# Per-stream semaphore bundle of the expert pipeline rewritten as a class, with unused semaphores, an import and a parameter removed

A Trainium2 kernel in raw Bass, reviewed for correctness before it was run.

## The reference

~~~python
import jax, jax.numpy as jnp
from jax import lax
import numpy as np
D_MODEL = 2048
BATCH = 1
SEQ = 256
DEPTH = 2
CHUNK = 64
Q_BLOCK = 128
MLA_HEADS = 8
MLA_Q_RANK = 512
MLA_KV_RANK = 512
MLA_NOPE = 128
MLA_ROPE = 64
MLA_V = 128
ROPE_THETA = 10000.0
GLA_HEADS = 4
GLA_DK = 128
GLA_DV = 256
GLA_GATE_RANK = 16
GLA_GATE_NORM = 16.0
SGU_BLOCK = 128
SGU_DFF = 2 * D_MODEL
SGU_HALF = SGU_DFF // 2
SGU_GROUPS = 16
SGU_GROUP_DIM = SGU_HALF // SGU_GROUPS
N_EXPERTS = 16
N_GROUPS = 4
EXPERTS_PER_GROUP = N_EXPERTS // N_GROUPS
GROUP_SCORE_K = 2
TOP_K = 2
D_EXPERT = 512
ALPHA = (2.0 * DEPTH) ** 0.25
BETA = (8.0 * DEPTH) ** -0.25
EPS = 1e-6
N_EVEN = (DEPTH + 1) // 2
N_ODD = DEPTH // 2
EVEN_WIDTHS = (MLA_Q_RANK, MLA_KV_RANK, MLA_ROPE,
               GLA_HEADS * GLA_DK, GLA_HEADS * GLA_DK, GLA_HEADS * GLA_DV,
               GLA_GATE_RANK, GLA_HEADS * GLA_DV)
EVEN_SPLITS = tuple(int(c) for c in np.cumsum(EVEN_WIDTHS)[:-1])
EVEN_IN = int(sum(EVEN_WIDTHS))
MIX_WIDTH = MLA_HEADS * MLA_V + GLA_HEADS * GLA_DV
kernel_name = "hybrid_mla_gla_gmlp_groupmoe_deepnorm"
def layer_norm(x, g, b):
    xf = x.astype(jnp.float32)
    mu = jnp.mean(xf, -1, keepdims=True)
    var = jnp.mean(jnp.square(xf - mu), -1, keepdims=True)
    return ((xf - mu) * lax.rsqrt(var + EPS) * g + b).astype(x.dtype)
def rms_norm(x, g):
    xf = x.astype(jnp.float32)
    return (xf * lax.rsqrt(jnp.mean(jnp.square(xf), -1, keepdims=True) + EPS) * g).astype(x.dtype)
def rope_tables(positions):
    inv = 1.0 / (ROPE_THETA ** (jnp.arange(0, MLA_ROPE, 2, dtype=jnp.float32) / MLA_ROPE))
    ang = positions.astype(jnp.float32)[..., None] * inv
    return jnp.cos(ang), jnp.sin(ang)
def apply_rope(x, cos, sin):
    x1, x2 = jnp.split(x.astype(jnp.float32), 2, axis=-1)
    return jnp.concatenate([x1 * cos - x2 * sin, x2 * cos + x1 * sin], -1).astype(x.dtype)
def mla(c_q, c_kv, k_rope, g_q, g_kv, w_uq, w_ukv, cos, sin):
    B, S, _ = c_q.shape
    q = jnp.einsum('bsr,rhd->bshd', rms_norm(c_q, g_q), w_uq)
    q_nope = q[..., :MLA_NOPE]
    q_rot = apply_rope(q[..., MLA_NOPE:], cos[:, :, None], sin[:, :, None])
    kv = jnp.einsum('bsr,rhd->bshd', rms_norm(c_kv, g_kv), w_ukv)
    k_nope, v = kv[..., :MLA_NOPE], kv[..., MLA_NOPE:]
    k_rot = apply_rope(k_rope, cos, sin)
    scale = (MLA_NOPE + MLA_ROPE) ** -0.5
    n_blk = S // Q_BLOCK
    qn = q_nope.reshape(B, n_blk, Q_BLOCK, MLA_HEADS, MLA_NOPE).transpose(1, 0, 2, 3, 4)
    qr = q_rot.reshape(B, n_blk, Q_BLOCK, MLA_HEADS, MLA_ROPE).transpose(1, 0, 2, 3, 4)
    key_chunk = jnp.arange(S) // CHUNK
    def block(args):
        i, qn_b, qr_b = args
        s = (jnp.einsum('bqhd,bkhd->bhqk', qn_b, k_nope)
             + jnp.einsum('bqhd,bkd->bhqk', qr_b, k_rot)).astype(jnp.float32) * scale
        q_chunk = (i * Q_BLOCK + jnp.arange(Q_BLOCK)) // CHUNK
        mask = key_chunk[None, :] <= q_chunk[:, None]
        p = jax.nn.softmax(jnp.where(mask, s, -jnp.inf), axis=-1).astype(v.dtype)
        return jnp.einsum('bhqk,bkhd->bqhd', p, v)
    o = lax.map(block, (jnp.arange(n_blk), qn, qr))
    return o.transpose(1, 0, 2, 3, 4).reshape(B, S, MLA_HEADS * MLA_V)
def gla(q, k, v, gate_lr, g_out, w_gk2, b_gk2, g_norm):
    B, S, _ = q.shape
    nc = S // CHUNK
    log_g = jax.nn.log_sigmoid((gate_lr @ w_gk2 + b_gk2).astype(jnp.float32)) / GLA_GATE_NORM
    qh = q.astype(jnp.float32).reshape(B, nc, CHUNK, GLA_HEADS, GLA_DK) * GLA_DK ** -0.5
    kh = k.astype(jnp.float32).reshape(B, nc, CHUNK, GLA_HEADS, GLA_DK)
    vh = v.astype(jnp.float32).reshape(B, nc, CHUNK, GLA_HEADS, GLA_DV)
    cum = jnp.cumsum(log_g.reshape(B, nc, CHUNK, GLA_HEADS, GLA_DK), axis=2)
    cum_end = cum[:, :, -1]
    k_dec = kh * jnp.exp(cum_end[:, :, None] - cum)
    upd = jnp.einsum('bclhk,bclhv->bchkv', k_dec, vh)
    decay = jnp.exp(cum_end)
    def step(state, inp):
        d, u = inp
        state = d[..., None] * state + u
        return state, state
    init = jnp.zeros((B, GLA_HEADS, GLA_DK, GLA_DV), jnp.float32)
    _, states = lax.scan(step, init, (decay.transpose(1, 0, 2, 3), upd.transpose(1, 0, 2, 3, 4)))
    o = jnp.einsum('bclhk,cbhkv->bclhv', qh, states)
    o = o.reshape(B, S, GLA_HEADS, GLA_DV).astype(q.dtype)
    o = rms_norm(o, g_norm) * jax.nn.silu(g_out.reshape(B, S, GLA_HEADS, GLA_DV))
    return o.reshape(B, S, GLA_HEADS * GLA_DV)
def spatial_gating(h, ln_g, ln_b, w_s, b_s):
    B, S, _ = h.shape
    u, v = h[..., :SGU_HALF], h[..., SGU_HALF:]
    v = layer_norm(v, ln_g, ln_b)
    nb = S // SGU_BLOCK
    vb = v.reshape(B, nb, SGU_BLOCK, SGU_GROUPS, SGU_GROUP_DIM)
    pos_chunk = jnp.arange(SGU_BLOCK) // CHUNK
    mask = pos_chunk[None, :] <= pos_chunk[:, None]
    w = jnp.where(mask[None], w_s, jnp.zeros_like(w_s))
    mixed = jnp.einsum('gij,bnjgc->bnigc', w, vb) + b_s.T[None, None, :, :, None]
    return u * mixed.reshape(B, S, SGU_HALF)
def grouped_moe(x, router_w, router_b, w_gate, w_up, w_down):
    B, S, D = x.shape
    t = x.reshape(B * S, D)
    scores = jax.nn.sigmoid((t @ router_w).astype(jnp.float32))
    biased = scores + router_b.astype(jnp.float32)
    grp = biased.reshape(-1, N_GROUPS, EXPERTS_PER_GROUP)
    grp_score = lax.top_k(grp, GROUP_SCORE_K)[0].sum(-1)
    best = jnp.argmax(grp_score, axis=-1)
    in_grp = jnp.repeat(jax.nn.one_hot(best, N_GROUPS, dtype=jnp.bool_), EXPERTS_PER_GROUP, axis=-1)
    _, idx = lax.top_k(jnp.where(in_grp, biased, -jnp.inf), TOP_K)
    gate = jnp.take_along_axis(scores, idx, axis=1)
    gate = gate / jnp.sum(gate, -1, keepdims=True)
    combine = jnp.einsum('tk,tke->te', gate, jax.nn.one_hot(idx, N_EXPERTS, dtype=jnp.float32)).astype(t.dtype)
    y = jnp.zeros_like(t)
    for e in range(N_EXPERTS):
        h = jax.nn.silu(t @ w_gate[e]) * (t @ w_up[e])
        y = y + combine[:, e:e + 1] * (h @ w_down[e])
    return y.reshape(B, S, D)
def setup_inputs(seed: int = 0) -> dict:
    key = jax.random.key(seed)
    ks = iter(jax.random.split(key, 32))
    nrm = lambda shape, s: jax.random.normal(next(ks), shape, jnp.float32) * s
    gain = lambda shape: 1.0 + nrm(shape, 0.02)
    offset = jax.random.randint(next(ks), (BATCH, 1), 0, 1024, jnp.int32) * CHUNK
    return {
        "x": nrm((BATCH, SEQ, D_MODEL), 1.0),
        "positions": offset + jnp.arange(SEQ, dtype=jnp.int32)[None, :],
        "ev_w_in": nrm((N_EVEN, D_MODEL, EVEN_IN), D_MODEL ** -0.5),
        "ev_q_norm": gain((N_EVEN, MLA_Q_RANK)),
        "ev_kv_norm": gain((N_EVEN, MLA_KV_RANK)),
        "ev_w_uq": nrm((N_EVEN, MLA_Q_RANK, MLA_HEADS, MLA_NOPE + MLA_ROPE), MLA_Q_RANK ** -0.5),
        "ev_w_ukv": nrm((N_EVEN, MLA_KV_RANK, MLA_HEADS, MLA_NOPE + MLA_V), MLA_KV_RANK ** -0.5),
        "ev_w_gk2": nrm((N_EVEN, GLA_GATE_RANK, GLA_HEADS * GLA_DK), GLA_GATE_RANK ** -0.5),
        "ev_b_gk2": nrm((N_EVEN, GLA_HEADS * GLA_DK), 0.1),
        "ev_gla_norm": gain((N_EVEN, GLA_DV)),
        "ev_w_out": nrm((N_EVEN, MIX_WIDTH, D_MODEL), MIX_WIDTH ** -0.5 * BETA),
        "od_w_in": nrm((N_ODD, D_MODEL, SGU_DFF), D_MODEL ** -0.5),
        "od_sgu_ln_g": gain((N_ODD, SGU_HALF)),
        "od_sgu_ln_b": nrm((N_ODD, SGU_HALF), 0.02),
        "od_w_s": nrm((N_ODD, SGU_GROUPS, SGU_BLOCK, SGU_BLOCK), SGU_BLOCK ** -0.5),
        "od_b_s": gain((N_ODD, SGU_GROUPS, SGU_BLOCK)),
        "od_w_out": nrm((N_ODD, SGU_HALF, D_MODEL), SGU_HALF ** -0.5 * BETA),
        "ln_mix_g": gain((DEPTH, D_MODEL)),
        "ln_mix_b": nrm((DEPTH, D_MODEL), 0.02),
        "ln_ffn_g": gain((DEPTH, D_MODEL)),
        "ln_ffn_b": nrm((DEPTH, D_MODEL), 0.02),
        "router_w": nrm((D_MODEL, N_EXPERTS), D_MODEL ** -0.5),
        "router_b": nrm((N_EXPERTS,), 0.01),
        "moe_w_gate": nrm((DEPTH, N_EXPERTS, D_MODEL, D_EXPERT), D_MODEL ** -0.5),
        "moe_w_up": nrm((DEPTH, N_EXPERTS, D_MODEL, D_EXPERT), D_MODEL ** -0.5),
        "moe_w_down": nrm((DEPTH, N_EXPERTS, D_EXPERT, D_MODEL), D_EXPERT ** -0.5 * BETA),
    }
def reference(x, positions, ev_w_in, ev_q_norm, ev_kv_norm, ev_w_uq, ev_w_ukv, ev_w_gk2,
              ev_b_gk2, ev_gla_norm, ev_w_out, od_w_in, od_sgu_ln_g, od_sgu_ln_b, od_w_s,
              od_b_s, od_w_out, ln_mix_g, ln_mix_b, ln_ffn_g, ln_ffn_b, router_w, router_b,
              moe_w_gate, moe_w_up, moe_w_down):
    cos, sin = rope_tables(positions)
    for i in range(DEPTH):
        j = i // 2
        if i % 2 == 0:
            h = x @ ev_w_in[j]
            c_q, c_kv, k_r, g_q, g_k, g_v, g_lr, g_o = jnp.split(h, EVEN_SPLITS, axis=-1)
            o_a = mla(c_q, c_kv, k_r, ev_q_norm[j], ev_kv_norm[j], ev_w_uq[j], ev_w_ukv[j], cos, sin)
            o_b = gla(g_q, g_k, g_v, g_lr, g_o, ev_w_gk2[j], ev_b_gk2[j], ev_gla_norm[j])
            mix = jnp.concatenate([o_a, o_b], axis=-1) @ ev_w_out[j]
        else:
            h = jax.nn.gelu(x @ od_w_in[j])
            mix = spatial_gating(h, od_sgu_ln_g[j], od_sgu_ln_b[j], od_w_s[j], od_b_s[j]) @ od_w_out[j]
        x = layer_norm(ALPHA * x + mix, ln_mix_g[i], ln_mix_b[i])
        ffn = grouped_moe(x, router_w, router_b, moe_w_gate[i], moe_w_up[i], moe_w_down[i])
        x = layer_norm(ALPHA * x + ffn, ln_ffn_g[i], ln_ffn_b[i])
    return x
_drawn_inputs = setup_inputs
def setup_inputs(seed=0):
    import zlib
    import numpy as np
    out = dict(_drawn_inputs(seed))
    spreads = {}
    factors = {'ev_q_norm': 8.0,
     'ev_kv_norm': 8.0,
     'ev_gla_norm': 8.0,
     'od_sgu_ln_g': 8.0,
     'od_sgu_ln_b': 16.099,
     'od_b_s': 18.724}
    for name, (base, spread) in spreads.items():
        noise = np.random.default_rng([zlib.crc32(name.encode()), seed]).standard_normal(out[name].shape)
        drawn = base * np.exp(spread * noise) if base else spread * noise
        out[name] = __import__('jax').numpy.asarray(drawn.astype(out[name].dtype))
    for name, factor in factors.items():
        out[name] = (out[name] * factor).astype(out[name].dtype)
    return out
~~~

## The kernel before

This version passed the check below.

Parts that the change does not touch are left out, as marked.

~~~python
from contextlib import ExitStack
from types import SimpleNamespace
import numpy as np
import concourse.bass as bass
from concourse import mybir
ALU = mybir.AluOpType
ACT = mybir.ActivationFunctionType
AX_X = mybir.AxisListType.X
F32 = mybir.dt.float32
F32R = mybir.dt.float32r
I32 = mybir.dt.int32
P = 128
D = 2048
SEQ = 256
TT = SEQ // P
KT = D // P
NB = 512
NBLK = D // NB
DEPTH = 2
CHUNK = 64
HEADS, NOPE, ROPE, VD = 8, 128, 64, 128
HALF = ROPE // 2
RANK = 512
GH, GDK, GDV, GRANK = 4, 128, 256, 16
W_IN = 4176
CQ, CKV, KR, GQ, GK, GV, LR, GO = 0, 512, 1024, 1088, 1600, 2112, 3136, 3152
GROUPS = 16
NEXP, NGRP, EPG, DEXP = 16, 4, 4, 512
CAP = 128
ALPHA = (2.0 * DEPTH) ** 0.25
EPS = 1e-6
BIG = 3.0e38
FAR = 4096.0
C2PI_A, C2PI_B = 6.28125, 0.0019350051879882812
C2PI_C = 2 * np.pi - C2PI_A - C2PI_B
PI_IN = 3.1415925
ROUND = 12582912.0
IN0_FULL = 8
SB_IN0, SB_OUT0 = 0, 9
SB_MOE0 = SB_OUT0 + NBLK
SB_IN1 = SB_MOE0 + 3 * NEXP
SB_OUT1 = SB_IN1 + 8
SB_MOE1 = SB_OUT1 + NBLK
N_ATT_BLOCKS = 2
T_IN0, T_OUT0, T_R0, T_IN1, T_OUT1, T_R1 = range(0, 48, 8)
def land_block(sb):
    return sb + (N_ATT_BLOCKS if sb >= SB_OUT0 else 0)
CONST = {}
# ... lines 49 to 53 left out
CW = _at
# ... lines 55 to 72 left out
FILLS = (
# ... lines 74 to 88 left out
FILL_AT = {(n, i): k for k, (n, i, _) in enumerate(FILLS)}
EMPTIED = {}
# ... lines 91 to 93 left out
def build(nc, A, out):
    with ExitStack() as ctx:
        def sem(name):
            return ctx.enter_context(nc.semaphore(name))
# ... lines 98 to 109 left out
        X = sb("X", [P, TT, D])
# ... lines 111 to 132 left out
        H = sb("H", [P, TT, W_IN], offset=b_at)
# ... lines 134 to 143 left out
        o = [split_at]
        def over(name, shape, where=o):
            t = sb(name, shape, offset=where[0])
            where[0] += 4 * int(np.prod(shape[1:]))
# ... lines 148 to 179 left out
        hT_hi = moe_buf("hT_hi", [P, 4, CAP], F32R)
        hT_lo = moe_buf("hT_lo", [P, 4, CAP], F32R)
        hid = moe_buf("hid", [P, DEXP])
        gsil = moe_buf("gsil", [P, DEXP])
        y_hi = moe_buf("y_hi", [P, 2, NB], F32R)
        y_lo = moe_buf("y_lo", [P, 2, NB], F32R)
        place_r = moe_buf("place_r", [P, TT, CAP], F32R)
        place = moe_buf("place", [P, TT, CAP])
        placeT = moe_buf("placeT", [P, SEQ], F32R)
        route = moe_buf("route", [P, 16, TT, NEXP])
        rank = moe_buf("rank", [P, TT, NEXP])
        comb = moe_buf("comb", [P, TT, NEXP])
        cur = moe_buf("cur", [P, 3, TT])
        rt_hi = sb("rt_hi", [P, 2, 4, P], F32R, offset=b_at)
        rt_lo = sb("rt_lo", [P, 2, 4, P], F32R, offset=b_at + 4096)
        o4 = [b_at]
        UV = over("UV", [P, TT, 2 * D], o4)
        U, V = UV[:, :, 0:D], UV[:, :, D:2 * D]
        ws = over("ws", [P, GROUPS, P], o4)
        bs = over("bs", [GROUPS, P], o4)
        bsT = over("bsT", [P, GROUPS], o4)
        wsT = sb("wsT", [P, GROUPS, P], offset=t_at)
        end = max(st_at + 400, o3[0], o4[0])
        assert base + end <= nc.sbuf_usable_end, (base + end, nc.sbuf_usable_end)
        stats = small[:, 0:TT * 4 * 6].rearrange("p (a n s) -> p a n s", a=TT, n=4)
        meanvar = small[:, 48:52].rearrange("p (a s) -> p a s", a=TT)
        inv_var = small[:, 52:54]
        rstd = small[:, 54:56]
        shift = small[:, 56:58]
        bank = [ctx.enter_context(nc.psum_tensor(f"bank{i}", [P, NB], F32)) for i in range(8)]
        const_in, x_in, rows_in, ws_in = sem("const_in"), sem("x_in"), sem("rows_in"), sem("ws_in")
        out_stored = sem("out_stored")
        t_filled, t_high, t_low = sem("t_filled"), sem("t_high"), sem("t_low")
        gemm_out_a, gemm_out_v = sem("gemm_out_a"), sem("gemm_out_v")
        rows_used = sem("rows_used")
        ln_recip, ln_root, ln_shift, ln_scaled, x_ready = (sem(n) for n in ("ln_recip", "ln_root", "ln_shift",
                                                                              "ln_scaled", "x_ready"))
        rw_high, rw_split = sem("rw_high"), sem("rw_split")
        att_filled, att_out_a, att_out_v = sem("att_filled"), sem("att_out_a"), sem("att_out_v")
        bias_in = sem("bias_in")
        trig_ready, trig_done = sem("trig_ready"), sem("trig_done")
        rms_sq, rms_rec, rms_root, c_normed, kr_rotated, ones_set = (sem(n) for n in (
            "rms_sq", "rms_rec", "rms_root", "c_normed", "kr_rotated", "ones_set"))
        z_soft, logg_ready, kdec_ready, go_silu, ob_sq, ob_rec, ob_root = (sem(n) for n in (
            "z_soft", "logg_ready", "kdec_ready", "go_silu", "ob_sq", "ob_rec", "ob_root"))
        sufexp, qr_rotated, s_shifted, p_ready = (sem(n) for n in ("sufexp", "qr_rotated", "s_shifted", "p_ready"))
        x_high, x_low = sem("x_high"), sem("x_low")
        logits_done, sigm_done, sel_ready, rank_done, rank_ready, flag_ready, x_scaled = (sem(n) for n in (
            "logits_done", "sigm_done", "sel_ready", "rank_done", "rank_ready", "flag_ready", "x_scaled"))
        sgu_filled, sgu_out, wsT_copied, wsT_ready, v_ready, moe_over = (sem(n) for n in (
            "sgu_filled", "sgu_out", "wsT_copied", "wsT_ready", "v_ready", "moe_over"))
        chain_a, chain_v, chain_p = sem("chain_a"), sem("chain_v"), sem("chain_p")
        def stream(tag):
            names = ("hi_done", "lo_done", "used", "silu_done", "h_done", "xg_fill_h", "xg_fill_l", "xg_out_h",
                     "xg_out_l", "hT_fill", "hT_hi_done", "hT_lo_done", "pt_fill", "pt_done", "place_ready",
                     "place_r_ready", "y_hi_done", "y_lo_done", "scat_fill", "acc_done", "cur_ready", "cur_seen", "cur_v",
                     "acc0_done", "landed0", "landed1", "landed2", "landed3")
            s = SimpleNamespace(**{n: sem(tag + n) for n in names})
            s.landed = [s.landed0, s.landed1, s.landed2, s.landed3]
            return s
        main = stream("")
        overflow = [stream(f"over{layer}_") for layer in range(DEPTH)]
        landed = main.landed
        def ge(eng, s, value):
            if not (isinstance(value, int) and value <= 0):
                eng.wait_ge(s, value)
        class Chain:
            def __init__(self, eng, s):
                self.eng, self.s, self.n = eng, s, 0
            def __call__(self, ins):
                self.n += 1
                ins.then_inc(self.s, 1)
            def wait(self):
                self.eng.wait_ge(self.s, self.n)
        w_in0 = A["ev_w_in"][0].rearrange("(p t) n -> p t n", t=KT)
        w_in1 = A["od_w_in"][0].rearrange("(p t) n -> p t n", t=KT)
        w_out1 = A["od_w_out"][0].rearrange("(p t) n -> p t n", t=KT)
        w_out0 = A["ev_w_out"][0].rearrange("(h p t) n -> h p t n", h=2, t=KT // 2)
        w_uq = A["ev_w_uq"][0].rearrange("(p c) h d -> p c h d", c=4)
        w_ukv = A["ev_w_ukv"][0].rearrange("(p c) h d -> p c h d", c=4)
        out_v = out.rearrange("b (a p) d -> p (b a) d", p=P)
        x_v = A["x"].rearrange("b (a p) d -> p (b a) d", p=P)
        pos_v = A["positions"].rearrange("b (a p) -> p (b a)", p=P)
        def land(j, n=NB):
            return w_land[:, j, 0:4 * n].rearrange("p (c n) -> p c n", c=4)
        def hi(j, n=NB):
            return w_hi[:, j, 0:4 * n].rearrange("p (c n) -> p c n", c=4)
        def lo(j, n=NB):
            return w_lo[:, j, 0:4 * n].rearrange("p (c n) -> p c n", c=4)
        def moe_src(layer, e, part, j):
            if part < 2:
                w = A[("moe_w_gate", "moe_w_up")[part]][layer, bass.ds(e, 1)]
                return w.rearrange("o (p t) n -> (o p) t n", t=KT)[:, 4 * j:4 * j + 4, :]
            w = A["moe_w_down"][layer, bass.ds(e, 1)]
            return w.rearrange("o (p t) n -> (o p) t n", t=4)[:, :, j * NB:(j + 1) * NB]
        def over_experts(eng, body):
            body(0, True, False)
            with eng.Fori(1, NEXP - 1) as e:
                body(e, False, False)
            body(NEXP - 1, False, True)
        block = ctx.enter_context(nc.Block())
        @block.sync
        def _(sp):
            sp.dma_start(X[:, 0, :], x_v[:, 0, :]).then_inc(x_in, 16)
            sp.dma_start(X[:, 1, :], x_v[:, 1, :]).then_inc(x_in, 16)
            def load(lb, j, src, s=main, n=NB):
                sp.dma_start(land(j, n), src).then_inc(s.landed[j], 16)
            for j in range(4):
                load(0, j, w_in0[:, 4 * j:4 * j + 4, 0:NB])
            with sp.Fori(1, IN0_FULL) as b:
                for j in range(4):
                    sp.wait_ge(main.lo_done, 4 * (b - 1) + j + 1)
                    load(b, j, w_in0[:, 4 * j:4 * j + 4, bass.ds(b * NB, NB)])
            tail = W_IN - IN0_FULL * NB
            for j in range(4):
                sp.wait_ge(main.lo_done, 4 * (IN0_FULL - 1) + j + 1)
                load(IN0_FULL, j, w_in0[:, 4 * j:4 * j + 4, IN0_FULL * NB:W_IN], n=tail)
            att_units = (
# ... lines 298 to 300 left out
            for b in range(2):
                for j in range(4):
                    if b == 0:
                        sp.wait_ge(main.lo_done, 4 * IN0_FULL + j + 1)
                    else:
                        sp.wait_ge(att_filled, FILL_AT[(("z", 1), ("qr", 1), ("qn", 1), ("qn", 3))[j]] + 1)
                    if b == 0 and j == 0:
                        sp.dma_start(w_land[0:GRANK, 0, 0:NB], A["ev_w_gk2"][0]).then_inc(landed[0], 16)
                        sp.dma_start(w_land[GRANK:GRANK + 1, 0, 0:NB], A["ev_b_gk2"]).then_inc(bias_in, 16)
                        continue
                    src = att_units[b][j]
                    heads = src.shape[2]
                    sp.dma_start(w_land[:, j, :].rearrange("p (c h d) -> p c h d", c=4, h=heads), src) \
                        .then_inc(landed[j], 16)
            for b in range(NBLK):
                for j in range(4):
                    if b == 0:
                        sp.wait_ge(att_filled, FILL_AT[(("kn", 1), ("kn", 3), ("v", 1), ("v", 3))[j]] + 1)
                    else:
                        sp.wait_ge(main.lo_done, 4 * (SB_OUT0 + b - 1) + j + 1)
                    load(0, j, w_out0[j // 2, :, 4 * (j % 2):4 * (j % 2) + 4, b * NB:(b + 1) * NB])
            def experts(layer, s, sb0):
                def body(e, first, last):
                    for part in range(3):
                        for j in range(4):
                            if not (first and part == 0 and sb0 == 0):
                                sp.wait_ge(s.lo_done, 4 * (sb0 + 3 * e + part - 1) + j + 1)
                            load(0, j, moe_src(layer, e, part, j), s)
                over_experts(sp, body)
            def overflow_pass(layer):
                sp.wait_ge(flag_ready, layer + 1)
                many = sp.value_load(flag[0:1, layer:layer + 1])
                with sp.If(many > CAP):
                    sp.wait_ge(main.lo_done, 4 * ((SB_MOE0, SB_MOE1)[layer] + 3 * NEXP))
                    experts(layer, overflow[layer], 0)
                    sp.wait_ge(overflow[layer].lo_done, 4 * 3 * NEXP)
            experts(0, main, SB_MOE0)
            overflow_pass(0)
            with sp.Fori(0, 8) as b:
                for j in range(4):
                    sp.wait_ge(main.lo_done, 4 * (SB_IN1 + b - 1) + j + 1)
                    load(0, j, w_in1[:, 4 * j:4 * j + 4, bass.ds(b * NB, NB)])
            for b in range(NBLK):
                for j in range(4):
                    sp.wait_ge(main.lo_done, 4 * (SB_OUT1 + b - 1) + j + 1)
                    load(0, j, w_out1[:, 4 * j:4 * j + 4, b * NB:(b + 1) * NB])
            experts(1, main, SB_MOE1)
            overflow_pass(1)
            for k in range(TT * NBLK):
                a, n = k // NBLK, k % NBLK
                sp.wait_ge(x_ready, 3 * TT * NBLK + k + 1)
                sp.dma_start(out_v[:, a, n * NB:(n + 1) * NB], X[:, a, n * NB:(n + 1) * NB]).then_inc(out_stored, 16)
            sp.wait_ge(out_stored, 16 * TT * NBLK)
        @block.gpsimd
        def _(pool):
# ... lines 356 to 367 left out
            def experts(layer, s, e0, iota):
                def one_hot(e, dst, ready, col, count):
                    pool.tensor_copy(cur[:, col, :], rank[:, :, bass.ds(e, 1)].rearrange("p a o -> p (a o)")) \
                        .then_inc(s.cur_ready, 1)
                    pool.wait_ge(s.cur_ready, count)
                    pool.sem_inc(s.cur_seen, 1)
                    for a in range(TT):
                        ins = pool.tensor_scalar(dst[:, a, :], cst(iota), cur[:, col, a:a + 1], None, ALU.is_equal)
                    ins.then_inc(ready, 1)
                def body(e, first, last):
                    E = e0 + e
                    ge(pool, s.pt_fill, E)
                    one_hot(e, place, s.place_ready, 0, 2 * E + 2)
                    if last:
                        return
                    pool.wait_ge(s.xg_fill_l, 4 * (E + 1))
                    one_hot(e + 1, place_r, s.place_r_ready, 1, 2 * E + 3)
                one_hot(0, place_r, s.place_r_ready, 1, 2 * e0 + 1)
# ... lines 386 to 390 left out
                over_experts(pool, body)
            def moe(layer):
                pool.wait_ge(rank_ready, layer + 1)
                pool.wait_ge(flag_ready, layer + 1)
                experts(layer, main, layer * NEXP, "iota0")
                many = pool.value_load(flag[0:1, layer:layer + 1])
                with pool.If(many > CAP):
                    pool.wait_ge(main.scat_fill, 4 * NEXP * (layer + 1))
                    experts(layer, overflow[layer], 0, "iota1")
            load_rows(A["ln_mix_g"][0:1], A["ln_mix_b"][0:1], 0)
# ... lines 401 to 411 left out
        def _(pe):
# ... lines 413 to 425 left out
            def gemm_block(sb, pair, n=NB):
                for j in range(4):
                    pe.wait_ge(main.lo_done, 4 * sb + j + 1)
                    for a in range(TT):
                        for c in range(4):
                            t = 4 * j + c
                            ins = three(bank[2 * pair + a][:, 0:n], xT_hi[:, t, a * P:(a + 1) * P],
                                        xT_lo[:, t, a * P:(a + 1) * P], hi(j, n)[:, c, :], lo(j, n)[:, c, :],
                                        t == 0, t == KT - 1)
                    ins.then_inc(main.used, 1)
            pe.wait_ge(const_in, 16 * 7)
            pe.wait_ge(x_in, 32)
# ... lines 438 to 481 left out
            end(ins)
            pe.wait_ge(landed[0], 16 * (IN0_FULL + 2))
            pe.wait_ge(bias_in, 16)
            emptied("lrT")
# ... lines 486 to 490 left out
            emptied("cqT", 1)
            pe.wait_ge(landed[1], 16 * (IN0_FULL + 2))
            for a in range(TT):
                b = begin("qr", a)
# ... lines 495 to 505 left out
            for i in range(4):
                if i % 2 == 0:
                    pe.wait_ge(landed[2 + i // 2], 16 * (IN0_FULL + 2))
                per_head("qn", i, 2 + i // 2, cqT)
            for a in range(TT):
# ... lines 511 to 529 left out
            for i in range(4):
                if i % 2 == 0:
                    pe.wait_ge(landed[i // 2], 16 * (IN0_FULL + 3))
                per_head("kn", i, i // 2, ckvT)
            for i in range(4):
                half, a = i // 2, i % 2
                if a == 0:
                    pe.wait_ge(landed[2 + half], 16 * (IN0_FULL + 3))
                b = begin("v", i)
                for c in range(4):
# ... lines 540 to 542 left out
            for i in range(4):
                a, q = i // 2, i % 2
                b = begin("qrT", i)
                pe.wait_ge(qr_rotated, a + 1)
                for k in range(4):
                    ins = pe.transpose(b[0:ROPE, k * P:(k + 1) * P], qrr[:, a, 4 * q + k, :], ident)
# ... lines 549 to 576 left out
            for i in range(6):
                b = begin("pT", i)
                pe.wait_ge(p_ready, 1 if i < 2 else 2)
                for k in range(4):
                    if i < 2:
# ... lines 582 to 607 left out
            def route_tokens(layer):
# ... lines 609 to 620 left out
                for g in range(8):
                    a, q = g // 4, g % 4
                    pe.wait_ge(x_ready, (2 * layer) * 8 + 4 * (a + 1))
                    if g >= 2:
                        pe.wait_ge(t_low, t0 + g - 1)
# ... lines 626 to 642 left out
            def gather(s, E, groups):
                for g in groups:
# ... lines 645 to 647 left out
                    for c in range(4):
                        t = 4 * q + c
                        for a in range(TT):
                            ins = pe.matmul(bank[4 + part][:, c * P:(c + 1) * P], src[:, a, t:D:KT], place_r[:, a, :],
                                            start=a == 0, stop=a == TT - 1)
                    ins.then_inc((s.xg_fill_h, s.xg_fill_l)[part], 1)
            def scatter(s, m, half):
                pe.wait_ge(s.y_lo_done, m + 1)
                ge(pe, s.acc_done, m)
                for a in range(TT):
                    pe.matmul(bank[6 + a][:], placeT[:, a * P:(a + 1) * P], y_hi[:, half, :], start=True, stop=False)
                    ins = pe.matmul(bank[6 + a][:], placeT[:, a * P:(a + 1) * P], y_lo[:, half, :],
                                    start=False, stop=True)
                ins.then_inc(s.scat_fill, 1)
            def experts(layer, s, sb0, e0):
                pe.wait_ge(s.place_r_ready, e0 + 1)
                gather(s, e0, range(8))
                def body(e, first, last):
                    E, B = e0 + e, sb0 + 3 * e
                    for part in range(2):
                        if part == 0:
                            pe.wait_ge(s.xg_out_h, 4 * (E + 1))
                            pe.wait_ge(s.xg_out_l, 4 * (E + 1))
                            ge(pe, s.h_done, E)
                        for j in range(4):
                            pe.wait_ge(s.lo_done, 4 * (B + part) + j + 1)
                            for c in range(4):
                                t = 4 * j + c
                                ins = three(bank[part][:], xg_hi[:, t, :], xg_lo[:, t, :], hi(j)[:, c, :],
                                            lo(j)[:, c, :], t == 0, t == KT - 1)
                            ins.then_inc(s.used, 1)
                            if part == 0 and j == 0 and not first:
                                scatter(s, 4 * E - 1, 1)
                    pe.wait_ge(s.place_ready, E + 1)
                    for a in range(TT):
                        ins = pe.transpose(bank[2][:, a * P:(a + 1) * P], place[:, a, :], ident)
                    ins.then_inc(s.pt_fill, 1)
                    if not last:
                        pe.wait_ge(s.place_r_ready, E + 2)
                        gather(s, E + 1, range(4))
                    pe.wait_ge(s.h_done, E + 1)
                    for c in range(4):
                        ins = pe.transpose(bank[3][:, c * P:(c + 1) * P], hid[:, c:DEXP:4], ident)
                    ins.then_inc(s.hT_fill, 1)
                    if not last:
                        gather(s, E + 1, range(4, 8))
                    for n in range(4):
                        pe.wait_ge(s.lo_done, 4 * (B + 2) + n + 1)
                        if n == 0:
                            pe.wait_ge(s.hT_lo_done, E + 1)
                            pe.wait_ge(s.pt_done, E + 1)
                        if n >= 2:
                            pe.wait_ge(s.y_lo_done, 4 * E + n - 1)
                        for c in range(4):
                            ins = three(bank[2 + n % 2][:], hT_hi[:, c, :], hT_lo[:, c, :], hi(n)[:, c, :],
                                        lo(n)[:, c, :], c == 0, c == 3)
                        ins.then_inc(s.used, 1)
                        if n:
                            scatter(s, 4 * E + n - 1, (n - 1) % 2)
                    if last:
                        scatter(s, 4 * E + 3, 1)
                over_experts(pe, body)
            def moe(layer):
                route_tokens(layer)
                pe.wait_ge(x_low, 8 * (layer + 1))
# ... lines 713 to 715 left out
                with pe.If(many > CAP):
                    pe.wait_ge(main.acc_done, 4 * NEXP * (layer + 1))
                    experts(layer, overflow[layer], 0, 0)
            moe(0)
            transposes(T_IN1, lambda a, t: X[:, a, t:D:KT],
                       lambda a, q: pe.wait_ge(x_ready, 8 + 4 * (a + 1)))
            pe.wait_ge(t_low, T_IN1 + 8)
            gemm_block(SB_IN1, 0)
# ... lines 724 to 753 left out
        def _(act):
# ... lines 755 to 783 left out
            def in0_out(b, half, n=NB):
                act.wait_ge(main.used, 4 * b + 4)
                act.copy(H[:, 0, bass.ds(b * NB, n)], bank[2 * half][:, 0:n]).then_inc(gemm_out_a, 1)
            with act.Fori(0, IN0_FULL // 2 - 1) as i:
# ... lines 788 to 866 left out
            for a, S in enumerate((S0, S1)):
                act.wait_ge(s_shifted, a + 1)
                act.activation(S[:], S[:], ACT.Exp).then_inc(p_ready, 1)
            for i in range(6):
                b = filled("pT", i)
# ... lines 872 to 879 left out
            def experts(s, sb0, e0, lb0):
# ... lines 881 to 883 left out
                def body(e, first, last):
                    E, B, L = e0 + e, sb0 + 3 * e, lb0 + 3 * e
                    split(B + 1, L + 1, s)
                    split(B + 2, L + 2, s, js=range(3))
                    act.wait_ge(s.used, 4 * B + 8)
                    act.activation(gsil[:], bank[0][:], ACT.Silu).then_inc(s.silu_done, 1)
                    act.wait_ge(s.pt_fill, E + 1)
                    act.copy(placeT[:], bank[2][:, 0:SEQ]).then_inc(s.pt_done, 1)
                    if not last:
                        tokens_out(s, E + 1, 0)
                        tokens_out(s, E + 1, 1)
                    act.wait_ge(s.hT_fill, E + 1)
                    act.copy(hT_hi[:], bank[3][:].rearrange("p (c s) -> p c s", c=4)).then_inc(s.hT_hi_done, 1)
                    if not last:
                        tokens_out(s, E + 1, 2)
                        tokens_out(s, E + 1, 3)
                    split(B + 2, L + 2, s, js=[3])
                    for n in range(4):
                        act.wait_ge(s.used, 4 * B + 8 + n + 1)
                        ge(act, s.scat_fill, 4 * E + n - 1)
                        act.copy(y_hi[:, n % 2, :], bank[2 + n % 2][:]).then_inc(s.y_hi_done, 1)
                        if not last:
                            split(B + 3, L + 3, s, js=[n])
                over_experts(act, body)
            def tokens_out(s, E, q):
                act.wait_ge(s.xg_fill_h, 4 * E + q + 1)
                act.copy(xg_hi[:, 4 * q:4 * q + 4, :], bank[4][:].rearrange("p (c s) -> p c s", c=4)) \
                    .then_inc(s.xg_out_h, 1)
            def moe(layer):
                layer_norm((0, 3)[layer])
                for k in range(TT * NBLK):
                    a, n = k // NBLK, k % NBLK
                    act.wait_ge(x_ready, 16 * layer + k + 1)
                    act.copy(x_hi[:, a, n * NB:(n + 1) * NB], X[:, a, n * NB:(n + 1) * NB]).then_inc(x_high, 1)
                transposed((T_R0, T_R1)[layer], lambda g: rt_hi[:, g % 2])
# ... lines 919 to 925 left out
                with act.If(many > CAP):
                    act.wait_ge(main.used, 4 * (sb0 + 3 * NEXP))
                    act.wait_ge(main.scat_fill, 4 * NEXP * (layer + 1))
                    experts(overflow[layer], 0, 0, 0)
                layer_norm((1, 4)[layer])
# ... lines 931 to 934 left out
            def in1_out(b, half):
                act.wait_ge(main.used, 4 * (SB_IN1 + b) + 4)
                for a in range(TT):
                    act.activation(UV[:, a, bass.ds(b * NB, NB)], bank[2 * half + a][:], ACT.Gelu_apprx_tanh) \
# ... lines 939 to 960 left out
        def _(dve):
            chain = Chain(dve, chain_v)
            def split(sb, s=main, n=NB, js=range(4)):
                for j in js:
                    dve.wait_ge(s.hi_done, 4 * sb + j + 1)
                    dve.tensor_tensor(w_lo[:, j, 0:4 * n], w_land[:, j, 0:4 * n], w_hi[:, j, 0:4 * n], ALU.subtract) \
                        .then_inc(s.lo_done, 1)
            def transposed(t0, high, low):
                for g in range(8):
# ... lines 970 to 974 left out
            def block_stats(x, a, n):
                chain(dve.bn_stats(stats[:, a, n, :], x[:, a, n * NB:(n + 1) * NB]))
            def layer_norm(k, x, signal):
                chain.wait()
                for a in range(TT):
# ... lines 980 to 991 left out
                for m in range(TT * NBLK + 1):
# ... lines 993 to 996 left out
                    if m:
                        v, _, b = views[m - 1]
                        dve.wait_ge(chain_v, chain.n - (1 if m < TT * NBLK else 0))
                        dve.tensor_tensor(v, v, b, ALU.add).then_inc(signal, 1)
                dve.wait_ge(signal, {0: 8, 1: 16, 2: 8, 3: 24, 4: 32}[k])
                dve.sem_inc(rows_used, 1)
            dve.wait_ge(const_in, 16 * 7)
# ... lines 1004 to 1032 left out
            def in0_out(b, half, n=NB):
                dve.wait_ge(main.used, 4 * b + 4)
                dve.tensor_copy(H[:, 1, bass.ds(b * NB, n)], bank[2 * half + 1][:, 0:n]).then_inc(gemm_out_v, 1)
            with dve.Fori(0, IN0_FULL // 2 - 1) as i:
# ... lines 1037 to 1084 left out
            for a in range(TT):
# ... lines 1086 to 1096 left out
                dve.wait_ge(att_out_v, EMPTIED[("qr", a)][1])
                dve.tensor_tensor(qrr[:, a, :, HALF:ROPE], rtmp[:, 0], rtmp[:, 1], ALU.add).then_inc(qr_rotated, 1)
                dve.wait_ge(qr_rotated, a + 1)
            for a in range(TT):
                dve.wait_ge(att_out_a, EMPTIED[("suf", a)][1])
# ... lines 1102 to 1104 left out
            for i in range(8):
                b = filled("upd", i)
                for k in range(2):
# ... lines 1108 to 1111 left out
                    else:
                        dve.wait_ge(att_out_v, EMPTIED[("upd", i - 2)][1])
                        dve.wait_ge(chain_v, chain.n)
                        ins = dve.scalar_tensor_tensor(states[:, h, c, :], states[:, h, c - 1, :],
                                                       dec[:, h, c:c + 1], upd, ALU.mult, ALU.add)
# ... lines 1117 to 1137 left out
            for a, S in enumerate((S0, S1)):
# ... lines 1139 to 1145 left out
                dve.tensor_tensor(S[:], S[:], mx.unsqueeze(2).to_broadcast([P, HEADS, keys]), ALU.subtract) \
                    .then_inc(s_shifted, 1)
            for a, S in enumerate((S0, S1)):
                dve.wait_ge(p_ready, a + 1)
                chain(dve.tensor_reduce(att[:, 56 + HEADS * a:56 + HEADS * (a + 1)], S[:], AX_X, ALU.add))
            chain.wait()
# ... lines 1152 to 1160 left out
            def out_projection(sb0, ev0):
                for b in range(NBLK):
                    if b + 1 < NBLK:
                        split(sb0 + b + 1)
                    dve.wait_ge(main.used, 4 * (sb0 + b) + 4)
                    for a in range(TT):
                        v = X[:, a, b * NB:(b + 1) * NB]
# ... lines 1168 to 1230 left out
            def tokens_out(s, E, q):
                dve.wait_ge(s.xg_fill_l, 4 * E + q + 1)
                dve.tensor_copy(xg_lo[:, 4 * q:4 * q + 4, :], bank[5][:].rearrange("p (c s) -> p c s", c=4)) \
                    .then_inc(s.xg_out_l, 1)
            def experts(s, sb0, e0):
                split(sb0, s)
                for q in range(4):
                    tokens_out(s, e0, q)
                def add(E, n):
                    m = 4 * E + n
                    dve.wait_ge(s.scat_fill, m + 1)
                    ge(dve, s.acc_done, m - 3)
                    for a in range(TT):
                        v = X[:, a, n * NB:(n + 1) * NB]
                        ins = dve.scalar_tensor_tensor(v, bank[6 + a][:], cur[:, 2, a:a + 1], v, ALU.mult, ALU.add)
                        if a == 0:
                            ins.then_inc(s.acc0_done, 1)
                    ins.then_inc(s.acc_done, 1)
                def body(e, first, last):
                    E, B = e0 + e, sb0 + 3 * e
                    ge(dve, s.acc_done, 4 * E)
                    dve.tensor_copy(cur[:, 2, :], comb[:, :, bass.ds(e, 1)].rearrange("p a o -> p (a o)")) \
                        .then_inc(s.cur_v, 1)
                    split(B + 1, s)
                    split(B + 2, s, js=range(3))
                    dve.wait_ge(s.silu_done, E + 1)
                    dve.tensor_tensor(hid[:], gsil[:], bank[1][:], ALU.mult).then_inc(s.h_done, 1)
                    if not last:
                        tokens_out(s, E + 1, 0)
                        tokens_out(s, E + 1, 1)
                    dve.wait_ge(s.hT_hi_done, E + 1)
                    dve.tensor_tensor(hT_lo[:], bank[3][:].rearrange("p (c s) -> p c s", c=4), hT_hi[:],
                                      ALU.subtract).then_inc(s.hT_lo_done, 1)
                    if not last:
                        tokens_out(s, E + 1, 2)
                        tokens_out(s, E + 1, 3)
                    split(B + 2, s, js=[3])
                    dve.wait_ge(s.cur_v, E + 1)
                    for n in range(4):
                        dve.wait_ge(s.y_hi_done, 4 * E + n + 1)
                        dve.tensor_tensor(y_lo[:, n % 2, :], bank[2 + n % 2][:], y_hi[:, n % 2, :], ALU.subtract) \
                            .then_inc(s.y_lo_done, 1)
                        if n:
                            add(E, n - 1)
                        if not last:
                            split(B + 3, s, js=[n])
                    add(E, 3)
                over_experts(dve, body)
            def moe(layer, signal=x_ready):
                layer_norm((0, 3)[layer], X, x_ready)
                for k in range(TT * NBLK):
                    a, n = k // NBLK, k % NBLK
                    v = slice(n * NB, (n + 1) * NB)
                    dve.wait_ge(x_high, 8 * layer + k + 1)
                    dve.tensor_tensor(x_lo[:, a, v], X[:, a, v], x_hi[:, a, v], ALU.subtract).then_inc(x_low, 1)
                transposed((T_R0, T_R1)[layer], lambda g: rt_hi[:, g % 2], lambda g: rt_lo[:, g % 2])
                route_tokens(layer)
                dve.wait_ge(x_scaled, layer + 1)
                experts(main, (SB_MOE0, SB_MOE1)[layer], layer * NEXP)
                dve.wait_ge(flag_ready, layer + 1)
                many = dve.value_load(flag[0:1, layer:layer + 1])
                with dve.If(many > CAP):
                    dve.wait_ge(main.acc_done, 4 * NEXP * (layer + 1))
                    experts(overflow[layer], 0, 0)
                    dve.wait_ge(overflow[layer].acc_done, 4 * NEXP)
                    dve.wait_ge(overflow[layer].acc0_done, 4 * NEXP)
                dve.wait_ge(main.acc_done, 4 * NEXP * (layer + 1))
                dve.wait_ge(main.acc0_done, 4 * NEXP * (layer + 1))
                dve.sem_inc(moe_over, 1)
                for n in range(NBLK):
                    for a in range(TT):
                        block_stats(X, a, n)
                layer_norm((1, 4)[layer], X, x_ready)
            moe(0)
            transposed(T_IN1, group_of(xT_hi), group_of(xT_lo))
            for b in range(8):
                split(SB_IN1 + b)
            split(SB_OUT1)
            for n in range(NBLK):
                for a in range(TT):
                    dve.wait_ge(gemm_out_a, IN0_FULL + 1 + 2 * (4 + n) + a + 1)
                    block_stats(V, a, n)
            layer_norm(2, V, v_ready)
            dve.wait_ge(wsT_copied, 5)
            dve.memset(wsT[CHUNK:P, :, 0:CHUNK], 0.0).then_inc(wsT_ready, 1)
            for i in range(8):
                dve.wait_ge(sgu_filled, 5 + i + 1)
                for k in range(2):
                    g = 2 * i + k
                    u = U[:, :, g * P:(g + 1) * P]
                    ins = dve.scalar_tensor_tensor(
                        u, bank[i % 4][:, k * 2 * P:(k + 1) * 2 * P].rearrange("p (a c) -> p a c", a=TT),
                        bsT[:, g:g + 1], u, ALU.add, ALU.mult)
                    if k == 0:
# ... lines 1325 to 1329 left out
_INS = ["x", "positions", "ev_w_in", "ev_q_norm", "ev_kv_norm", "ev_w_uq", "ev_w_ukv", "ev_w_gk2", "ev_b_gk2",
        "ev_gla_norm", "ev_w_out", "od_w_in", "od_sgu_ln_g", "od_sgu_ln_b", "od_w_s", "od_b_s", "od_w_out",
        "ln_mix_g", "ln_mix_b", "ln_ffn_g", "ln_ffn_b", "router_w", "router_b", "moe_w_gate", "moe_w_up", "moe_w_down"]
def kernel(**inputs):
# ... lines 1334 to 1337 left out
    for name in _INS + ["const"]:
        a = np.ascontiguousarray(constants() if name == "const" else inputs[name])
        arrays[f"in_{name}"] = a
        A[name] = nc.dram_tensor(f"in_{name}", a.shape, mybir.dt.from_np(a.dtype), kind="ExternalInput").ap()
    out = nc.dram_tensor("out_x", (1, SEQ, D), F32, kind="ExternalOutput").ap()
# ... lines 1343 to 1346 left out
~~~

## The change

The change tidies how the kernel declares its semaphores. The set that each expert stream needs (the main stream and one overflow stream per layer) moves from a `SimpleNamespace` built from a name list to a small `Stream` class that groups related semaphores and holds the four landing semaphores as a list. The semaphores `sufexp` and `chain_p`, the `SimpleNamespace` import and the `signal` parameter of the vector engine's `moe` are no longer needed and go. The instruction streams of the engines are meant to stay as they were.

~~~diff
--- before.py
+++ after.py
@@ -1,6 +1,5 @@
 from contextlib import ExitStack
-from types import SimpleNamespace
 import numpy as np
 import concourse.bass as bass
 from concourse import mybir
 ALU = mybir.AluOpType
@@ -221,25 +220,32 @@
         rms_sq, rms_rec, rms_root, c_normed, kr_rotated, ones_set = (sem(n) for n in (
             "rms_sq", "rms_rec", "rms_root", "c_normed", "kr_rotated", "ones_set"))
         z_soft, logg_ready, kdec_ready, go_silu, ob_sq, ob_rec, ob_root = (sem(n) for n in (
             "z_soft", "logg_ready", "kdec_ready", "go_silu", "ob_sq", "ob_rec", "ob_root"))
-        sufexp, qr_rotated, s_shifted, p_ready = (sem(n) for n in ("sufexp", "qr_rotated", "s_shifted", "p_ready"))
+        qr_rotated, s_shifted, p_ready = (sem(n) for n in ("qr_rotated", "s_shifted", "p_ready"))
         x_high, x_low = sem("x_high"), sem("x_low")
         logits_done, sigm_done, sel_ready, rank_done, rank_ready, flag_ready, x_scaled = (sem(n) for n in (
             "logits_done", "sigm_done", "sel_ready", "rank_done", "rank_ready", "flag_ready", "x_scaled"))
         sgu_filled, sgu_out, wsT_copied, wsT_ready, v_ready, moe_over = (sem(n) for n in (
             "sgu_filled", "sgu_out", "wsT_copied", "wsT_ready", "v_ready", "moe_over"))
-        chain_a, chain_v, chain_p = sem("chain_a"), sem("chain_v"), sem("chain_p")
-        def stream(tag):
-            names = ("hi_done", "lo_done", "used", "silu_done", "h_done", "xg_fill_h", "xg_fill_l", "xg_out_h",
-                     "xg_out_l", "hT_fill", "hT_hi_done", "hT_lo_done", "pt_fill", "pt_done", "place_ready",
-                     "place_r_ready", "y_hi_done", "y_lo_done", "scat_fill", "acc_done", "cur_ready", "cur_seen", "cur_v",
-                     "acc0_done", "landed0", "landed1", "landed2", "landed3")
-            s = SimpleNamespace(**{n: sem(tag + n) for n in names})
-            s.landed = [s.landed0, s.landed1, s.landed2, s.landed3]
-            return s
-        main = stream("")
-        overflow = [stream(f"over{layer}_") for layer in range(DEPTH)]
+        chain_a, chain_v = sem("chain_a"), sem("chain_v")
+        class Stream:
+            def __init__(self, tag):
+                def s(name):
+                    return sem(tag + name)
+                self.landed = [s(f"landed{j}") for j in range(4)]
+                self.hi_done, self.lo_done, self.used = s("hi_done"), s("lo_done"), s("used")
+                self.xg_fill_h, self.xg_fill_l = s("xg_fill_h"), s("xg_fill_l")
+                self.xg_out_h, self.xg_out_l = s("xg_out_h"), s("xg_out_l")
+                self.silu_done, self.h_done, self.hT_fill = s("silu_done"), s("h_done"), s("hT_fill")
+                self.hT_hi_done, self.hT_lo_done = s("hT_hi_done"), s("hT_lo_done")
+                self.cur_ready, self.cur_seen, self.cur_v = s("cur_ready"), s("cur_seen"), s("cur_v")
+                self.place_ready, self.place_r_ready = s("place_ready"), s("place_r_ready")
+                self.pt_fill, self.pt_done = s("pt_fill"), s("pt_done")
+                self.y_hi_done, self.y_lo_done, self.scat_fill = s("y_hi_done"), s("y_lo_done"), s("scat_fill")
+                self.acc0_done, self.acc_done = s("acc0_done"), s("acc_done")
+        main = Stream("")
+        overflow = [Stream(f"over{layer}_") for layer in range(DEPTH)]
         landed = main.landed
         def ge(eng, s, value):
             if not (isinstance(value, int) and value <= 0):
                 eng.wait_ge(s, value)
@@ -1275,9 +1281,9 @@
                         if not last:
                             split(B + 3, s, js=[n])
                     add(E, 3)
                 over_experts(dve, body)
-            def moe(layer, signal=x_ready):
+            def moe(layer):
                 layer_norm((0, 3)[layer], X, x_ready)
                 for k in range(TT * NBLK):
                     a, n = k // NBLK, k % NBLK
                     v = slice(n * NB, (n + 1) * NB)
~~~

## The check

The check is the build for the chip, then a run in the instruction-level simulator with its race detector on. The run must end, and the outputs must be finite and agree with the reference within bounds. The ways it can end:

A. it passes
B. a data race: two accesses to the same memory (SBUF, PSUM or DRAM) that nothing orders, a PSUM bank conflict among them
C. a semaphore race: a wait that different increments can meet, or an increment or clear that is not ordered with a wait and can change what the wait sees
D. deadlock or hang: instructions wait on each other for ever, whether the build finds the cycle, the simulator stops, or the run times out
E. NaN or inf turns up in an output or on the way
F. wrong values: finite, but they differ from the reference by more than the check allows
G. a read of memory that was never written or still holds another tile's data, or an access out of bounds
H. the build refuses the kernel: no space, an operand or instruction that the hardware rules do not allow, or a check of the builder such as low-precision accumulation
I. the chip stops the program with an error

## The review, before the run

No wait, increment, operand or loop bound is edited. The kernel can only change if a semaphore is lost, two attributes become one semaphore, a deleted name is still used, or the renumbering matters.

**Completeness of the bundle.** The old list has 28 names: 24 plain ones and `landed0` to `landed3`. In `__init__` the running total is:
- 4 `landed`, then `hi_done`, `lo_done`, `used` (7)
- four `xg_*` (11)
- `silu_done`, `h_done`, `hT_fill` (14)
- `hT_hi_done`, `hT_lo_done` (16)
- three `cur_*` (19)
- two `place_*` (21)
- two `pt_*` (23)
- `y_hi_done`, `y_lo_done`, `scat_fill` (26)
- `acc0_done`, `acc_done` (28)

Every attribute read in the visible engine code is among them, including the rarer `s.cur_seen`, `s.cur_v` and `overflow[layer].acc0_done`.

**Aliasing.** Two attributes sharing one semaphore would give a wait that foreign increments could meet. Each tuple assignment has as many calls as targets, in matching order, and no string occurs twice. `acc0_done` and `acc_done` stay distinct, so the first-half and second-half accumulate signals are not merged. The tags `""`, `over0_` and `over1_` keep the three streams apart, with the same names as before.

**Scoping.** `sem` is a local function of `build`, and a method of a class nested in `build` closes over it normally. The inner `s(name)` closes over `tag`. The comprehension for `landed` runs inside `__init__`, so it sees `s`. `ctx.enter_context` still runs under the open `ExitStack`. `landed = main.landed` still gives a list, as `landed[2 + i // 2]` and `s.landed[j]` need.

**Counts.** These are unchanged. For example, `landed[0]` receives nine input-projection loads and then `ev_w_gk2`, which meets `16 * (IN0_FULL + 2)` = 160. The bias load stays on `bias_in`. An overflow stream starts from zero for its layer, so `overflow[layer].lo_done` reaches 4·3·16 = 192, and the sync queue's final overflow wait asks for that number.

**Semaphore budget.** The declarations shown came to 59 plus 3·28 = 143 and now come to 141. Two fewer are taken, so pressure falls. The new allocation order changes indices only; the code shown addresses semaphores by object.

**Removed `signal` parameter.** The vector engine's `moe` is shown whole and never reads `signal`; both `layer_norm` calls pass `x_ready`. The first call is `moe(0)`. The second lies in omitted lines. The store loop waits for `x_ready` at `3 * TT * NBLK + k + 1`, up to 32, which agrees with layer norm 4 signalling `x_ready`. A plain `moe(1)` fits.

**Removed `sufexp`, `chain_p` and `SimpleNamespace`.** This is the place that deserves the least trust, because a leftover use in an omitted line would be a `NameError` while the kernel is built. The evidence is against one:
- The vector code for the suffix decay waits on `att_out_a` through `EMPTIED[("suf", a)][1]`, so that hand-off already has a semaphore.
- The visible pool code orders its own chain with `cur_ready` and `pool.wait_ge(s.cur_ready, count)`, with no `Chain` over `chain_p`.
- The only visible `SimpleNamespace` use is in the deleted function.
- A direct use of `landed0` as an attribute would also break, but every visible use goes through the list.

**Buffers, banks and numerics.** `place_r`, `cur`, `y_hi`, `y_lo`, banks 0 to 7 and the split of the weights keep their writers, readers and waits, so races, stale reads, NaN and accuracy stand as in the version that passed.

Chances: A 94%, B 0.5%, C 0.5%, D 0.5%, E 0.3%, F 0.4%, G 0.3%, H 3.3%, I 0.2%.

Forecast: A

## The result

The version passed the check.

## Which parts matter

Each of these was run through the same check:

- the change without its part at lines 2 to 2 (from `from types import SimpleNamespace`) of the kernel before: passed the check
- the change without its part at lines 225 to 225 (from `sufexp, qr_rotated, s_shifted, p_ready = (sem(n) for n in ("sufexp", "`) of the kernel before: passed the check

## Why

The change edits declarations only. No wait, increment, operand, address or loop bound in an engine body differs, apart from the header of the vector engine's `moe`. The likely ways for it to fail are therefore three: a semaphore lost, two attributes sharing one semaphore, or a deleted name still in use.

**The bundle is complete.** The deleted `names` tuple has 28 entries. `Stream.__init__` makes 24 attributes and the four semaphores of `self.landed = [s(f"landed{j}") for j in range(4)]`, again 28, with the same names. Less common users are covered too: `pool.sem_inc(s.cur_seen, 1)`, `dve.wait_ge(s.cur_v, E + 1)` and `dve.wait_ge(overflow[layer].acc0_done, 4 * NEXP)`. An attribute missing from the class but used in a line that the build executes would have raised an `AttributeError` while the kernel was built.

**No two attributes share a semaphore.** In each tuple assignment the strings match the targets in number and order, and no string repeats. What a slip such as `self.acc0_done, self.acc_done = s("acc0_done"), s("acc0_done")` would do is not settled here, since nothing printed shows how the builder treats a repeated name. One object bound to both attributes would be harmful. In `add`, the instruction for `a == 0` would then also raise `acc_done`, and `ge(pe, s.acc_done, m)` could pass before the vector engine had read `bank[6 + a]` for the second token tile. The class makes one `sem` call, with its own name, per semaphore, so this does not arise.

**Streams stay apart.** `main = Stream("")` and `Stream(f"over{layer}_")` make three separate sets, so each overflow stream still counts from zero. The sync queue's last wait on it, `sp.wait_ge(overflow[layer].lo_done, 4 * 3 * NEXP)`, asks for 192, which is 4 slices times 3 parts times 16 experts. One shared stream would have met such waits with counts of the main pass.

**The landing list keeps its shape.** `s.landed[j]` in `load` and `landed[2 + i // 2]` on the tensor engine both index a list. `landed[0]` gets nine input-projection loads and then `ev_w_gk2`, so `16 * (IN0_FULL + 2)` is 160, as before.

**Deleted names.** `sufexp`, `chain_p`, `SimpleNamespace` and the parameter `signal` have no use in the printed lines. A use in a line that the build executes would have stopped it with a `NameError`, or a `TypeError` for a call that passes `signal`. The pass of the whole change rules that out, omitted lines included.

Two runs left out a part. With the import of `SimpleNamespace` kept, the check passed. With the declaration of `sufexp` kept, it passed as well. So the result depends on neither removal: here the unused import and the unused semaphore did not change the outcome, though the semaphore does take one of the core's semaphores.

The evidence does not settle everything. No run leaves out the class, the removal of `chain_p` or the removal of `signal` alone; they are covered only by runs that contain all three, the whole change and the two runs above. The overflow branches run only when `many > CAP`, and nothing printed shows whether the check's inputs take them. The build traces their bodies in any case, so their attribute names resolve, but their behaviour at run time may not have been exercised.

## On a chip

A run on a chip is not run. The printed code keeps every wait and increment and allocates two semaphores fewer, 141 in the declarations shown, so nothing shown gives this change a new hazard there. Nothing shown gives a reason for timing that the simulator does not model to differ from the version before.

## The review in hindsight

The forecast was right. The deciding step was the count of the bundle, 28 semaphores before and 28 after, together with the check that each tuple assignment matches in number and order and that the three tags keep the streams apart.

The place named as deserving the least trust was a leftover use of `sufexp`, `chain_p` or `SimpleNamespace` in an omitted line. The review could only argue against it from the printed code, such as the pool engine ordering its work with `cur_ready`. The pass of the whole change closes it for every line that the build executes. The two runs with a part left out agree: keeping the import or keeping `sufexp` made no difference.

Under "Aliasing" the review checked both the separate `sem` calls and that no string occurs twice. Distinct objects are what matter, and since nothing printed shows how the builder treats a repeated name, checking both was sound.

## What to carry to other kernels

When a group of semaphores is declared in a new form, count and compare the names on both sides, match each target with its call, and check that separate streams still get separate objects. Then search every engine body for each deleted name and for calls that pass a deleted parameter. Here, with all of these intact, the rewritten declarations passed, and keeping an unused import or an unused semaphore passed too.
